# A change to a kernel

A Trainium2 kernel in Tile. Each change is traced through the code before it is run; then its result is given, and at the end why.

## The inputs

From the reference program:

~~~python
D_MODEL = 1024
BATCH = 1
SEQ = 256
DEPTH = 4
N_MIXERS = 3
N_LAYERS_A = (DEPTH + 2) // 3
N_LAYERS_B = (DEPTH + 1) // 3
N_LAYERS_C = DEPTH // 3
HEAD_DIM = 64
ROT_DIM = HEAD_DIM // 4
ROPE_THETA = 500000.0
NORM_EPS = 1e-6
NEG_INF = -1e30
Q_BLOCK = 128
DIFF_HEADS = D_MODEL // (2 * HEAD_DIM)
DIFF_QK_WIDTH = DIFF_HEADS * 2 * HEAD_DIM
DIFF_V_DIM = 2 * HEAD_DIM
DIFF_SUBLN_EPS = 1e-5
MOBA_HEADS = D_MODEL // HEAD_DIM
MOBA_BLOCK = 256
MOBA_TOPK = 3
NSA_HEADS = D_MODEL // HEAD_DIM
NSA_GROUPS = NSA_HEADS // 4
NSA_REP = NSA_HEADS // NSA_GROUPS
NSA_Q_BLOCK = 64
CMP_LEN = 32
CMP_STRIDE = 16
CMP_HIDDEN = 4 * HEAD_DIM
SLC_BLOCK = 64
SLC_TOPK = 16
WINDOW = 512
FORCED_SCORE = 1e9
NSA_KV_WIDTH = NSA_GROUPS * HEAD_DIM
NSA_IN_WIDTH = NSA_HEADS * HEAD_DIM + 6 * NSA_KV_WIDTH + 3 * NSA_HEADS
D_FF = 2816
kernel_name = "hybrid_diff_moba_nsa_macaron_trunk"
_drawn_inputs = setup_inputs
def setup_inputs(seed: int = 0) -> dict:
    key = jax.random.key(seed)
    ks = jax.random.split(key, 15)
    def nrm(k, shape):
        return jax.random.normal(k, shape, jnp.float32)
    def w(k, shape, fan_in):
        return nrm(k, shape) * fan_in ** -0.5
    return {
        "x": nrm(ks[0], (BATCH, SEQ, D_MODEL)),
        "norm_g": 1.0 + 0.05 * nrm(ks[1], (DEPTH, 6, D_MODEL)),
        "ffn_w_in": w(ks[2], (DEPTH, 2, D_MODEL, 2 * D_FF), D_MODEL),
        "ffn_w_out": w(ks[3], (DEPTH, 2, D_FF, D_MODEL), D_FF),
        "diff_w_in": w(ks[4], (N_LAYERS_A, D_MODEL, 3 * DIFF_QK_WIDTH), D_MODEL),
        "diff_w_out": w(ks[5], (N_LAYERS_A, DIFF_HEADS * DIFF_V_DIM, D_MODEL), DIFF_HEADS * DIFF_V_DIM),
        "diff_lambda": 0.1 * nrm(ks[6], (N_LAYERS_A, 4, HEAD_DIM)),
        "diff_subln": 1.0 + 0.05 * nrm(ks[7], (N_LAYERS_A, DIFF_V_DIM)),
        "moba_w_in": w(ks[8], (N_LAYERS_B, D_MODEL, 3 * MOBA_HEADS * HEAD_DIM), D_MODEL),
        "moba_w_out": w(ks[9], (N_LAYERS_B, MOBA_HEADS * HEAD_DIM, D_MODEL), MOBA_HEADS * HEAD_DIM),
        "nsa_w_in": w(ks[10], (N_LAYERS_C, D_MODEL, NSA_IN_WIDTH), D_MODEL),
        "nsa_w_out": w(ks[11], (N_LAYERS_C, NSA_HEADS * HEAD_DIM, D_MODEL), NSA_HEADS * HEAD_DIM),
        "nsa_cmp_pe": 0.2 * nrm(ks[12], (N_LAYERS_C, 2, CMP_LEN, HEAD_DIM)),
        "nsa_cmp_w1": w(ks[13], (N_LAYERS_C, 2, CMP_LEN * HEAD_DIM, CMP_HIDDEN), CMP_LEN * HEAD_DIM),
        "nsa_cmp_w2": w(ks[14], (N_LAYERS_C, 2, CMP_HIDDEN, HEAD_DIM), CMP_HIDDEN),
    }
def setup_inputs(seed=0):
    import zlib
    import numpy as np
    out = dict(_drawn_inputs(seed))
    spreads = {}
    factors = {}
    for name, (base, spread) in spreads.items():
        noise = np.random.default_rng([zlib.crc32(name.encode()), seed]).standard_normal(out[name].shape)
        drawn = base * np.exp(spread * noise) if base else spread * noise
        out[name] = jnp.asarray(drawn.astype(out[name].dtype))
    for name, factor in factors.items():
        out[name] = (out[name] * factor).astype(out[name].dtype)
    return out
~~~

## The kernel

This version passes the check below. Parts that the changes do not touch are left out, as marked.

~~~python
import math
from contextlib import ExitStack
import numpy as np
import concourse.bass as bass
import concourse.tile as tile
from concourse import mybir
F32 = mybir.dt.float32
F32R = mybir.dt.float32r
AF = mybir.ActivationFunctionType
ALU = mybir.AluOpType
AX = mybir.AxisListType
PSUM = bass.MemoryType.PSUM
P = 128
S = 256
NT = S // P
D = 1024
KD = D // P
DEPTH = 4
DH = 64
NPAIR = D // P
D_FF = 2816
ROT = 16
NORM_EPS = 1e-6
SUBLN_EPS = 1e-5
NEG = -1e30
SCALE = DH ** -0.5
NSA_IN = 2608
CMP_LEN = 32
CMP_STRIDE = 16
NC_CMP = S // CMP_STRIDE - 1
CMP_HID = 256
NGRP = 4
IN_NAMES = ["x", "norm_g", "ffn_w_in", "ffn_w_out", "diff_w_in", "diff_w_out", "diff_lambda",
            "diff_subln", "moba_w_in", "moba_w_out", "nsa_w_in", "nsa_w_out", "nsa_cmp_pe",
            "nsa_cmp_w1", "nsa_cmp_w2", "rope"]
class Trunk:
    def __init__(self, tc, ctx, a):
        self.tc, self.nc, self.a = tc, tc.nc, a
        pool = lambda name, bufs, **k: ctx.enter_context(tc.tile_pool(name=name, bufs=bufs, **k))
# ... lines 40 to 46 left out
        self.tp = pool("tp", 2, space=PSUM)
        self.yy = pool("yy", 4, space=PSUM)
# ... lines 49 to 51 left out
    def consts(self):
        nc, c = self.nc, self.const
        self.h = []
        for t in range(NT):
            h = c.tile([P, D], F32, name=f"h{t}")
            nc.sync.dma_start(h, self.a["x"][0, t * P:(t + 1) * P, :])
            self.h.append(h)
        self.ident = c.tile([P, P], F32, name="ident")
# ... lines 60 to 62 left out
        self.negh = c.tile([P, 1], F32, name="negh")
        nc.gpsimd.memset(self.negh, -0.5)
    def attn_consts(self):
        nc, c = self.nc, self.const
        self.mask = c.tile([P, S], F32, name="mask")
# ... lines 68 to 70 left out
        self.cmask = c.tile([P, NT, CMP_STRIDE], F32, name="cmask")
# ... lines 72 to 76 left out
        self.seen = c.tile([P, 1], F32, name="seen")
# ... lines 78 to 80 left out
        self.rope_t = c.tile([P, NT, 2 * ROT], F32, name="rope_t")
        nc.sync.dma_start(self.rope_t, self.a["rope"].rearrange("(t p) c -> p t c", p=P))
    def stat(self, n=1):
        self.n += 1
        return self.small.tile([P, n], F32, tag=f"st{n}", name=f"st{self.n}", bufs=8)
    def power(self, v, n=1):
        r = self.stat(n)
        src = self.negh if n == 1 else self.negh.to_broadcast([P, n])
        self.nc.gpsimd.tensor_tensor(r, v, src, op=ALU.pow)
        return r
    def unit(self, W, r0, nk, c0, w, home=None):
        nc = self.nc
        self.n += 1
        raw = self.raw.tile([P, nk, w], F32, tag="raw", name=f"raw{self.n}")
        nc.sync.dma_start(raw, W[r0:r0 + nk * P, c0:c0 + w].rearrange("(k p) n -> p k n", p=P))
        return self.split_unit(raw, nk, w, home or self.wt)
    def split_unit(self, raw, nk, w, home):
        nc = self.nc
        hi = home.tile([P, nk, w], F32R, tag="hi", name=f"hi{self.n}")
        lo = home.tile([P, nk, w], F32R, tag="lo", name=f"lo{self.n}")
        for k in (slice(0, nk // 2), slice(nk // 2, nk)):
            self.hilo(raw[:, k], hi[:, k], lo[:, k])
        return hi, lo, nk, w
    def product(self, out, x, units, first=True, last=True, cols=None):
        nc = self.nc
        steps = []
        for kt, (hi, lo, nk, w) in units:
            s = slice(0, w) if cols is None else cols
            for k in range(nk):
                steps += [(x[0][:, kt + k, :], hi[:, k, s]), (x[0][:, kt + k, :], lo[:, k, s]),
                          (x[1][:, kt + k, :], hi[:, k, s])]
        for i, (l, r) in enumerate(steps):
            nc.tensor.matmul(out, l, r, start=first and i == 0, stop=last and i == len(steps) - 1)
    def hilo(self, src, hi, lo):
        self.nc.scalar.copy(hi, src)
        self.nc.vector.tensor_tensor(lo, src, hi.bitcast(F32), op=ALU.subtract)
    def bcast_row(self, row, tag):
        self.n += 1
        g = self.work.tile([P, row.shape[-1]], F32, tag=tag, name=f"{tag}{self.n}")
        self.nc.sync.dma_start(g, row[None, :].to_broadcast([P, row.shape[-1]]))
        return g
    def halves(self):
        return [(b, slice(b * 512, b * 512 + 512)) for b in range(2)]
    def scaled(self, t, g):
        self.n += 1
        x = self.work.tile([P, D], F32, tag="xg", name=f"xg{self.n}", bufs=2)
        for _, s in self.halves():
            self.nc.vector.tensor_tensor(x[:, s], self.h[t][:, s], g[:, s], op=ALU.mult)
        return x
    def xturn(self, x, b, X):
        self.n += 1
        tp = self.tp.tile([P, 4, P], F32, tag="tp", name=f"tpx{self.n}")
        for k in range(4):
            self.nc.tensor.transpose(tp[:, k, :], x[:, (4 * b + k) * P:(4 * b + k + 1) * P], self.ident)
        self.hilo(tp, X[0][:, 4 * b:4 * b + 4, :], X[1][:, 4 * b:4 * b + 4, :])
    def xtiles(self):
        self.n += 1
        return [self.xp.tile([P, KD, P], F32R, tag=tag, name=f"{tag}{self.n}") for tag in ("xh", "xl")]
    def rms(self, t):
        return self.power(self.mean_square([self.h[t][:, s] for _, s in self.halves()], 1.0))
    def mean_square(self, parts, f):
        nc = self.nc
        v = None
        for x in parts:
            self.n += 1
            junk = self.work.tile([P, 512], F32, tag="junk", name=f"junk{self.n}")
# ... lines 147 to 155 left out
    def finish(self, t, y, gpost, half, x=None, gg=None):
# ... lines 157 to 160 left out
        X = None
        if x is not None:
            yx = self.work.tile([P, D], F32, tag="yg", name=f"yx{n}")
            X = self.xtiles()
            for b, s in self.halves():
                nc.vector.tensor_tensor(yx[:, s], y[b], gg[:, s], op=ALU.mult)
            for b, s in self.halves():
                nc.vector.scalar_tensor_tensor(x[:, s], yx[:, s], r, x[:, s], op0=ALU.mult, op1=ALU.add)
                self.xturn(x, b, X)
        yg = self.work.tile([P, D], F32, tag="yg", name=f"yg{n}")
        for b, s in self.halves():
            nc.vector.tensor_tensor(yg[:, s], y[b], gpost[:, s], op=ALU.mult)
        for b, s in self.halves():
            nc.vector.scalar_tensor_tensor(self.h[t][:, s], yg[:, s], r, self.h[t][:, s], op0=ALU.mult, op1=ALU.add)
        return X and (X, self.rms(t))
    def out_product(self, t, y, x, units, first, last):
        for _ in self.out_steps(y, x, units, first, last):
            pass
    def out_steps(self, y, x, units, first, last):
        nc = self.nc
        steps = [(kt + k, u, k) for kt, u in units for k in range(u[2])]
        for i, (kt, (hi, lo, _, _), k) in enumerate(steps):
            f, l = first and i == 0, last and i == len(steps) - 1
            for b in range(2):
                s = slice(b * 512, b * 512 + 512)
                nc.tensor.matmul(y[b], x[0][:, kt, :], hi[:, k, s], start=f, stop=False)
                nc.tensor.matmul(y[b], x[0][:, kt, :], lo[:, k, s], start=False, stop=False)
            for b in range(2):
                s = slice(b * 512, b * 512 + 512)
                nc.tensor.matmul(y[b], x[1][:, kt, :], hi[:, k, s], start=False, stop=l)
            yield
    def ybanks(self, t):
        self.n += 1
        return [self.yy.tile([P, 512], F32, tag="yy", name=f"y{self.n}_{t}_{b}") for b in range(2)]
    def ffn(self, l, f, X, ahead, end):
        nc = self.nc
        with self.tc.tile_pool(name=f"ffn{l}{f}", bufs=2, reuse_waits="tile") as pool, \
                self.tc.tile_pool(name=f"wo{l}{f}", bufs=3, reuse_waits="tile") as wo:
            w_in, w_out = self.a["ffn_w_in"][l, f], self.a["ffn_w_out"][l, f]
            chunks = [(c, min(512, D_FF - c)) for c in range(0, D_FF, 512)]
            y = [None, None]
            G = {}
            def in_units(c0, w):
                if w == 512:
                    return [(0, self.unit(w_in, 0, 4, c0, w)), (4, self.unit(w_in, 512, 4, c0, w))]
                return [(0, self.unit(w_in, 0, 8, c0, w))]
            def gate_up(j):
# ... lines 208 to 212 left out
                for which, t in order:
                    ps = self.mm.tile([P, 512], F32, tag="mm", name=f"ps{l}{f}_{j}_{which}{t}")
                    self.product(ps[:, :w], X[t][0], uu if which else ug)
                    if which == 0:
                        sl[t] = pool.tile([P, 512], F32, tag="sl", name=f"sl{l}{f}_{j}_{t}")
                        nc.scalar.activation(sl[t][:, :w], ps[:, :w], AF.Silu, scale=X[t][1])
                    else:
                        g = pool.tile([P, 512], F32, tag="g", name=f"g{l}{f}_{j}_{t}")
# ... lines 221 to 223 left out
            def turn(j, t):
                n = chunks[j][1] // P
                g = G.pop((j, t))
                tp = self.tp.tile([P, 4, P], F32, tag="tp", name=f"tpg{l}{f}_{j}_{t}")
                for k in range(n):
                    nc.tensor.transpose(tp[:, k, :], g[:, k * P:(k + 1) * P], self.ident)
                gh = pool.tile([P, 4, P], F32R, tag="gh", name=f"gh{l}{f}_{j}_{t}", bufs=3)
                gl = pool.tile([P, 4, P], F32R, tag="gl", name=f"gl{l}{f}_{j}_{t}", bufs=3)
                self.hilo(tp[:, :n], gh[:, :n], gl[:, :n])
                G[j, t] = (gh, gl)
            def out_units(j):
                c0, w = chunks[j]
                return [(k, self.unit(w_out, c0 + k * P, 2, 0, D, wo)) for k in range(0, w // P, 2)]
            def out(j, t, units):
                if y[t] is None:
                    y[t] = self.ybanks(t)
                self.out_product(t, y[t], G.pop((j, t)), units, j == 0, j == len(chunks) - 1)
            last = len(chunks) - 1
            for j in range(len(chunks)):
                gate_up(j)
                if j == last:
                    ahead()
                turn(j, 0)
# ... lines 247 to 249 left out
                turn(j, 1)
                if j == last:
                    u2 = out_units(j)
                    out(j, 0, u2)
                    end(0, y[0])
                if j:
                    out(j - 1, 1, u)
                if j == last:
                    out(j, 1, u2)
                    end(1, y[1])
    def attention(self, l, _, X, ahead, end):
        kind, j = l % 3, l // 3
        with self.tc.tile_pool(name=f"attn{l}", bufs=2, reuse_waits="tile") as pool:
            self.pool = pool
            self.qT = pool.tile([P, NPAIR, S], F32, name=f"qT{l}", bufs=1)
            self.kT = pool.tile([P, NPAIR, 2, S], F32, name=f"kT{l}", bufs=1)
            self.nc.gpsimd.memset(self.kT, 0.0)
            self.oT = []
            for t in range(NT):
                oh = pool.tile([P, KD, P], F32R, name=f"oh{l}_{t}", bufs=1)
                ol = pool.tile([P, KD, P], F32R, name=f"ol{l}_{t}", bufs=1)
                self.oT.append((oh, ol))
            w_out = self.a[("diff_w_out", "moba_w_out", "nsa_w_out")[kind]][j]
            units = {}
            y = [None, None]
            def load(k):
                units[k] = (k, self.unit(w_out, k * P, 2, 0, D))
            def out(t, ks, first, last):
                if y[t] is None:
                    pool, tag = ((self.mm, "mm"), (self.yy, "yy"))[t]
                    self.n += 1
                    y[t] = [pool.tile([P, 512], F32, tag=tag, name=f"y{self.n}_{t}_{b}") for b in range(2)]
                return self.out_steps(y[t], self.oT[t], [units[k] for k in ks], first, last)
            def early():
                load(0)
                load(2)
                yield
                for i, _ in enumerate(out(0, (0, 2), True, False)):
                    while i < 3 and ("o", i + 1) not in self.done:
                        yield
                    yield
            self.done = set()
            main, side, quota = getattr(self, ("diff", "moba", "nsa")[kind])(l, j, X, early)
            self.main = main
            for s, _ in enumerate(side):
                for _ in range(quota(s)):
                    next(main, None)
# ... lines 297 to 301 left out
            if kind == 0:
                self.drain(out(1, (0, 2), True, False))
                self.subln()
            self.drain(out(0, (4, 6), False, True))
            end(0, y[0])
            self.drain(out(1, (4, 6) if kind == 0 else (0, 2, 4, 6), kind != 0, True))
            end(1, y[1])
    def until(self, *marks):
        while not self.done.issuperset(marks):
            next(self.main)
    def drain(self, g):
        for _ in g:
            pass
    def chunk(self, W, X, c0, w, nk, take):
        units = []
        def load():
            units.extend((k, self.unit(W, k * P, nk, c0, w)) for k in range(0, KD, nk))
        def run(t):
            self.n += 1
            ps = self.mm.tile([P, 512], F32, tag="mm", name=f"pw{self.n}")
            yield from self.steps(ps[:, :w], X[t][0], units)
            self.flush(take(t, ps[:, :w]))
            yield
        return load, run
    def flush(self, later=None):
        if self.later:
            self.later()
        self.later = later
    def steps(self, out, x, units, first=True, last=True):
        nc = self.nc
        todo = [(kt + k, u, k) for kt, u in units for k in range(u[2])]
        for i, (kt, (hi, lo, _, w), k) in enumerate(todo):
            nc.tensor.matmul(out, x[0][:, kt, :], hi[:, k, :], start=first and i == 0, stop=False)
            nc.tensor.matmul(out, x[0][:, kt, :], lo[:, k, :], start=False, stop=False)
            nc.tensor.matmul(out, x[1][:, kt, :], hi[:, k, :], start=False, stop=last and i == len(todo) - 1)
            yield
    def natural(self, ps, r, heads, dup=1):
        self.n += 1
        x = self.pool.tile([P, heads, dup, DH], F32, tag="nat", name=f"nat{self.n}")
        src = ps.rearrange("p (h d) -> p h d", d=DH)
        for i in range(dup):
            self.nc.scalar.activation(x[:, :, i, :], src, AF.Copy, scale=r)
        return x
    def rope(self, x, t):
        g = self.nc.gpsimd
        n, half = x.shape[1], ROT // 2
        self.n += 1
        s = self.pool.tile([P, n, ROT], F32, tag="rot", name=f"rot{self.n}", bufs=1)
        tab = lambda a, b: self.rope_t[:, t, None, a:b].to_broadcast([P, n, b - a])
        g.tensor_tensor(s[:, :, :half], x[:, :, half:ROT], tab(ROT, ROT + half), op=ALU.mult)
        g.tensor_tensor(s[:, :, half:], x[:, :, :half], tab(ROT + half, 2 * ROT), op=ALU.mult)
        g.tensor_tensor(x[:, :, :ROT], x[:, :, :ROT], tab(0, ROT), op=ALU.mult)
        g.tensor_tensor(x[:, :, :ROT], x[:, :, :ROT], s, op=ALU.add)
    def flip(self, x):
        self.n += 1
        tp = self.tp.tile([P, 4, P], F32, tag="tp", name=f"tpf{self.n}")
        for k in range(4):
            self.nc.tensor.transpose(tp[:, k, :], x[:, k * P:(k + 1) * P], self.ident)
        return tp
    def take_q(self, c, X):
        def take(t, ps):
            x = self.natural(ps, X[t][1], 8)
            self.rope(x[:, :, 0, :], t)
            def later():
                tp = self.flip(x.rearrange("p h u d -> p (h u d)"))
                self.nc.scalar.copy(self.qT[:, 4 * c:4 * c + 4, t * P:(t + 1) * P], tp)
                self.done.add(("q", c, t))
            return later
        return take
    def put_k(self, x, i0, t):
        tp = self.flip(x)
        s = slice(t * P, (t + 1) * P)
        self.nc.vector.tensor_copy(self.kT[:DH, i0:i0 + 4, 0, s], tp[:DH])
        self.nc.scalar.copy(self.kT[DH:, i0:i0 + 4, 1, s], tp[DH:])
    def take_k(self, c, X):
        def take(t, ps):
            x = self.natural(ps, X[t][1], 8)
            self.rope(x[:, :, 0, :], t)
            def later():
                self.put_k(x.rearrange("p h u d -> p (h u d)"), 4 * c, t)
                self.done.add(("k", c, t))
            return later
        return take
    def scores(self, i, kt, t):
        nc = self.nc
        nk = P * (t + 1)
        self.n += 1
        ps = self.yy.tile([P, 2, nk], F32, tag="yy", name=f"sc{self.n}")
        nc.tensor.matmul(ps, self.qT[:, i, t * P:(t + 1) * P], self.kT[:, kt, :, :nk], start=True, stop=True)
        e = self.pool.tile([P, 2, nk], F32, tag=f"e{t}", name=f"e{self.n}", bufs=3)
        top, tot = self.stat(2), self.stat(2)
        for c in range(2):
            nc.vector.tensor_tensor_reduce(e[:, c, :], ps[:, c, :], self.mask[:, S - nk:], -SCALE, 3e38,
                                           op0=ALU.add, op1=ALU.min, accum_out=top[:, c:c + 1])
        for c in range(2):
            nc.scalar.activation(e[:, c, :], e[:, c, :], AF.Exp, scale=-1.0, bias=top[:, c:c + 1],
                                 accum_out=tot[:, c:c + 1])
        r = self.stat(2)
        nc.vector.reciprocal(r, tot)
        return e, tot, r
    def turned(self, a0, a1):
        nc = self.nc
        self.n += 1
        tp = self.tp.tile([P, 4, P], F32, tag="tp", name=f"tpp{self.n}")
        for b, x in enumerate((a0, a1[:, :P], a1[:, P:])):
            nc.tensor.transpose(tp[:, b, :], x, self.ident)
        aT = self.pool.tile([P, 3, P], F32, tag="aT", name=f"aT{self.n}", bufs=3)
        (nc.scalar.copy if self.n % 2 else nc.vector.tensor_copy)(aT, tp[:, :3, :])
        return aT
    def pipeline(self, jobs, lag=2):
        held = {}
        for s in range(len(jobs) + lag):
            if s >= lag:
                held[s - lag] = jobs[s - lag][1](held[s - lag])
            yield
            if s < len(jobs):
                held[s] = jobs[s][0]()
            yield
            if s >= lag:
                jobs[s - lag][2](held.pop(s - lag))
            yield
    def mix(self, i, kt, v, marks, vmarks=(), coef=None, first=True, last=True, more=None):
        nc = self.nc
        def begin():
            self.until(*marks)
            e = []
            for t in range(NT):
                p, _, r = self.scores(i, kt, t)
                if coef is not None:
                    nc.vector.tensor_tensor(r, r, coef[t], op=ALU.mult)
                for c in range(2):
                    nc.vector.tensor_scalar(p[:, c, :], p[:, c, :], r[:, c:c + 1], None, op0=ALU.mult)
                e.append(p)
            return e
        def turn(e):
            return [self.turned(e[0][:, c, :], e[1][:, c, :]) for c in range(2)]
        def end(aT):
            self.until(*vmarks)
            if first:
                self.n += 1
                self.o = self.yy.tile([P, S], F32, tag="yy", name=f"o{self.n}")
            o = self.o
            if more:
                more(o)
            for c in range(2):
                nc.tensor.matmul(o, v(0, c), aT[c][:, :2, :], start=first and c == 0, stop=False,
                                 skip_group_check=True)
                nc.tensor.matmul(o[:, P:], v(1, c), aT[c][:, 2, :], start=False, stop=last and c == 1,
                                 skip_group_check=True)
            if last:
                for t in range(NT):
                    oh, ol = self.oT[t]
                    self.hilo(o[:, t * P:(t + 1) * P], oh[:, i, :], ol[:, i, :])
                self.done.add(("o", i))
        return begin, turn, end
    def moba(self, l, j, X, early):
        nc = self.nc
        W = self.a["moba_w_in"][j]
        vz = self.pool.tile([P, NT, NPAIR, 3, DH], F32, name=f"vz{l}", bufs=1)
        nc.gpsimd.memset(vz, 0.0)
        def take_v(c):
            def take(t, ps):
                src = ps.rearrange("p (i e d) -> p i e d", e=2, d=DH)
                nc.scalar.activation(vz[:, t, 4 * c:4 * c + 4, 0:3:2, :], src, AF.Copy, scale=X[t][1])
                self.done.add(("v", c, t))
            return take
        def job(i):
            return self.mix(i, i, lambda kt, c: vz[:, kt, i, c:c + 2, :].rearrange("p u d -> p (u d)"),
                            *self.marks(i))
        return self.three(W, X, take_v, [job(i) for i in range(NPAIR)], early)
    def marks(self, i):
        c = i // 4
        return [(x, c, t) for x in "qk" for t in range(NT)], [("v", c, t) for t in range(NT)]
    def three(self, W, X, take_v, jobs, early):
        qkv = [[self.chunk(W, X, c * 512, 512, 4, self.take_q(c, X)),
                self.chunk(W, X, D + c * 512, 512, 4, self.take_k(c, X)),
                self.chunk(W, X, 2 * D + c * 512, 512, 4, take_v(c))] for c in range(2)]
        def main():
            (lq, q), (lk, k), (lv, v) = qkv[1]
            yield from q(0)
            lk()
            yield from q(1)
            yield from k(0)
            lv()
            yield from k(1)
            yield from v(0)
            yield from v(1)
            yield from early()
        (lq, q), (lk, k), (lv, v) = qkv[0]
        lq()
        lk()
        self.drain(q(0))
        self.drain(k(0))
        self.drain(q(1))
        lv()
        self.drain(k(1))
        self.drain(v(0))
        qkv[1][0][0]()
        self.drain(v(1))
        return main(), self.pipeline(jobs), lambda s: 3 + (s + 1) % 2 if s < 13 else 2 if s in (13, 16) else 1 if s < 21 else s % 2
    def diff(self, l, j, X, early):
        nc, pool = self.nc, self.pool
        W = self.a["diff_w_in"][j]
        init = 0.8 - 0.6 * math.exp(-0.3 * l)
        v = pool.tile([P, NT, D], F32, name=f"v{l}", bufs=1)
        lam = pool.tile([P, 2, 2, DH], F32, name=f"lam{l}", bufs=1)
        nc.sync.dma_start(lam, self.a["diff_lambda"][j].rearrange("(a b) d -> a b d", a=2)[None]
                          .to_broadcast([P, 2, 2, DH]))
        prod = pool.tile([P, 2, DH], F32, name=f"prod{l}", bufs=1)
        nc.vector.tensor_tensor(prod, lam[:, :, 0, :], lam[:, :, 1, :], op=ALU.mult)
        ex = self.stat(2)
        nc.vector.tensor_reduce(ex, prod, op=ALU.add, axis=AX.X)
        nc.scalar.activation(ex, ex, AF.Exp)
        nlam = pool.tile([P, 1], F32, name=f"nlam{l}", bufs=1)
        nc.vector.tensor_scalar(nlam, ex[:, 1:2], ex[:, 0:1], -init, op0=ALU.subtract, op1=ALU.add)
        gsub = pool.tile([P, 1], F32, name=f"gsub{l}", bufs=1)
        nc.sync.dma_start(gsub, self.a["diff_subln"][j][:, None])
        gs = pool.tile([P, 1], F32, name=f"gs{l}", bufs=1)
        nc.vector.tensor_scalar(gs, gsub, 1.0 - init, None, op0=ALU.mult)
        ready, r0 = [], {}
        def take_v(c):
            def take(t, ps):
                nc.scalar.activation(v[:, t, c * 512:(c + 1) * 512], ps, AF.Copy, scale=X[t][1])
                self.done.add(("v", c, t))
            return take
        def subln():
            while ready:
                i, on = ready.pop(0)
                tp = self.flip(on.rearrange("p t h d -> p (t h d)"))
                for t in range(NT):
                    oh, ol = self.oT[t]
                    src = tp[:, 2 * t:2 * t + 2, :]
                    nc.scalar.activation(oh[:, i:i + 2, :], src, AF.Copy, scale=gs)
                    nc.vector.scalar_tensor_tensor(ol[:, i:i + 2, :], src, gs, oh[:, i:i + 2, :].bitcast(F32),
                                                   op0=ALU.mult, op1=ALU.subtract)
                self.done.update((("o", i), ("o", i + 1)))
        self.subln = subln
        def job(i):
            marks, vmarks = self.marks(i)
            def begin():
                self.until(*marks)
                if i % 2 == 0:
                    self.n += 1
                    self.r0 = self.small.tile([P, 4], F32, tag="r0", name=f"r0{self.n}")
                r0[i] = self.r0
                a = []
                for t in range(NT):
                    e, tot, r = self.scores(i, i, t)
                    c = 2 * t + i % 2
                    nc.vector.tensor_copy(self.r0[:, c:c + 1], r[:, 0:1])
                    f = self.stat()
                    nc.vector.scalar_tensor_tensor(f, r[:, 1:2], nlam, tot[:, 0:1], op0=ALU.mult, op1=ALU.mult)
                    nc.vector.scalar_tensor_tensor(e[:, 0, :], e[:, 1, :], f, e[:, 0, :],
                                                   op0=ALU.mult, op1=ALU.add)
                    a.append(e[:, 0, :])
                return a
            def turn(a):
                if i % 2:
                    subln()
                return self.turned(*a)
            def end(aT):
                self.until(*vmarks)
                s = i % 2
                if s == 0:
                    self.n += 1
                    self.o = self.yy.tile([P, NT, 2, P], F32, tag="yy", name=f"o{self.n}")
                o, vs = self.o, slice(i * P, (i + 1) * P)
                nc.tensor.matmul(o[:, 0, s, :], aT[:, 0, :], v[:, 0, vs], start=True, stop=True)
                nc.tensor.matmul(o[:, 1, s, :], aT[:, 1, :], v[:, 0, vs], start=True, stop=False)
                nc.tensor.matmul(o[:, 1, s, :], aT[:, 2, :], v[:, 1, vs], start=False, stop=True)
                if s == 0:
                    return
                self.n += 1
                o4 = o.rearrange("p t h d -> p (t h) d")
                ssq, ms = self.stat(4), self.stat(4)
                junk = self.work.tile([P, 512], F32, tag="junk", name=f"junks{self.n}")
                for k in range(4):
                    nc.scalar.activation(junk[:, :P], o4[:, k, :], AF.Square, accum_out=ssq[:, k:k + 1])
                for k in range(2):
                    nc.vector.tensor_tensor(ssq, ssq, r0[i], op=ALU.mult)
                nc.vector.tensor_scalar(ms, ssq, 1.0 / P, SUBLN_EPS, op0=ALU.mult, op1=ALU.add)
                r = self.power(ms, 4)
                nc.vector.tensor_tensor(r, r, r0[i], op=ALU.mult)
                on = pool.tile([P, NT, 2, P], F32, tag="on", name=f"on{self.n}", bufs=1)
                nc.vector.tensor_tensor(on.rearrange("p t h d -> p (t h) d"), o4,
                                        r[:, :, None].to_broadcast([P, 4, P]), op=ALU.mult)
                ready.append((i - 1, on))
            return begin, turn, end
        return self.three(W, X, take_v, [job(i) for i in range(NPAIR)], early)
    def nsa(self, l, j, X, early):
        nc, pool, a = self.nc, self.pool, self.a
        W = a["nsa_w_in"][j]
        kc0, ks0, kw0 = D, D + 512, D + 1024
        nb = CMP_STRIDE
        vz = pool.tile([P, NT, 2, 2 * NGRP + 1, DH], F32, name=f"vz{l}", bufs=1)
        nc.gpsimd.memset(vz, 0.0)
        gates = pool.tile([P, NT, 3, 2 * NPAIR], F32, name=f"gates{l}", bufs=1)
        kc = self.work.tile([P, NGRP, S], F32, tag="xg", name=f"kc{l}", bufs=2)
        vc = self.work.tile([P, NGRP, S], F32, tag="yg", name=f"vc{l}")
        for x in (kc, vc):
            nc.gpsimd.memset(x[DH:, :, S - nb:], 0.0)
        def blocks(dst, x, t):
            tp = self.flip(x.rearrange("p h u d -> p (h u d)"))
            n = P - nb
            nc.vector.tensor_copy(dst[:DH, :, t * P:(t + 1) * P], tp[:DH])
            if t == 0:
                nc.scalar.copy(dst[DH:, :, :n], tp[DH:, :, nb:])
            else:
                nc.scalar.copy(dst[DH:, :, n:n + P], tp[DH:])
        def turning(ps, t):
            x = self.natural(ps, X[t][1], NGRP, 2)
            for u in range(2):
                self.rope(x[:, :, u, :], t)
            return x
        def values(branch, t, ps):
            src = ps.rearrange("p (g d) -> p g d", d=DH)
            nc.scalar.activation(vz[:, t, branch, 1::2, :], src, AF.Copy, scale=X[t][1])
        def take_c(t, ps):
            k = turning(ps[:, :256], t)
            v = self.natural(ps[:, 256:], X[t][1], NGRP, 2)
            def later():
                blocks(kc, k, t)
                blocks(vc, v, t)
            return later
        def take_k(branch, t, ps):
            x = turning(ps, t)
            return lambda: self.put_k(x.rearrange("p h u d -> p (h u d)"), branch * NGRP, t)
        def take_s(t, ps):
            values(0, t, ps[:, 256:])
            return take_k(0, t, ps[:, :256])
        def take_w(t, ps):
            values(1, t, ps[:, :256])
            nr = self.stat()
            nc.vector.tensor_scalar(nr, X[t][1], -1.0, None, op0=ALU.mult)
            gt = gates[:, t].rearrange("p c h -> p h c")
            nc.scalar.activation(gt, ps[:, 256:].rearrange("p (h c) -> p h c", c=3), AF.Exp, scale=nr)
            gt = gates[:, t]
            nc.vector.tensor_scalar(gt, gt, 1.0, None, op0=ALU.add)
            nc.vector.reciprocal(gt, gt)
            if t == 0:
                nc.vector.tensor_scalar(gt[:, 0], gt[:, 0], self.seen, None, op0=ALU.mult)
        lc, pc = self.chunk(W, X, kc0, 512, 4, take_c)
        ls, ps = self.chunk(W, X, ks0, 512, 4, take_s)
        lq, pq = self.chunk(W, X, 0, 512, 4, self.take_q(0, X))
        lk, pk = self.chunk(W, X, kw0, 256, 8, lambda t, p: take_k(1, t, p))
        lw, pw = self.chunk(W, X, kw0 + 256, 304, 4, take_w)
        lr, pr = self.chunk(W, X, 512, 512, 4, self.take_q(1, X))
# ... lines 649 to 672 left out
        def compressed(g0):
            es = []
            for t in range(NT):
                self.n += 1
                ps = self.yy.tile([P, 4, 2, 2 * nb], F32, tag="yy", name=f"pc{self.n}")
                for k in range(4):
                    i = 2 * g0 + k
                    nc.tensor.matmul(ps[:, k], self.qT[:, i, t * P:(t + 1) * P], kcb[:, i // 2],
                                     start=True, stop=True)
                e = pool.tile([P, 8, 2 * nb], F32, tag="ec", name=f"ec{self.n}")
                nc.gpsimd.memset(e, 0.0)
                s = e[:, :, :nb]
                nc.vector.tensor_tensor(s, ps[:, :, :, :nb].rearrange("p a b n -> p (a b) n"),
                                        self.cmask[:, t, None, :].to_broadcast([P, 8, nb]), op=ALU.add)
                top, tot, r = self.stat(8), self.stat(8), self.stat(8)
                nc.vector.tensor_reduce(top, s, op=ALU.max, axis=AX.X)
                nc.vector.tensor_tensor(s, s, top[:, :, None].to_broadcast([P, 8, nb]), op=ALU.subtract)
                nc.scalar.activation(s, s, AF.Exp, scale=SCALE)
                nc.vector.tensor_reduce(tot, s, op=ALU.add, axis=AX.X)
                nc.vector.reciprocal(r, tot)
                nc.vector.tensor_tensor(r, r, gates[:, t, 0, 4 * g0:4 * g0 + 8], op=ALU.mult)
                nc.vector.tensor_tensor(s, s, r[:, :, None].to_broadcast([P, 8, nb]), op=ALU.mult)
                es.append(e)
            return es
        def comp_turn(es):
            pT = self.work.tile([P, 2, S], F32, tag="junk", name=f"pT{self.n}")
            for t, e in enumerate(es):
                self.n += 1
                tp = self.tp.tile([P, 4, P], F32, tag="tp", name=f"tpc{self.n}")
                for g in range(2):
                    nc.tensor.transpose(tp[:, g, :], e[:, 4 * g:4 * g + 4, :].rearrange("p r n -> p (r n)"), self.ident)
                nc.scalar.copy(pT[:, :, t * P:(t + 1) * P], tp[:, :2, :])
            return pT
        def job(i, b):
            g = i // 2
            def v(kt, c):
                return vz[:, kt, b, 2 * g + 1 - c:2 * g + 3 - c, :].rearrange("p u d -> p (u d)")
            def more(o):
                nc.tensor.matmul(o, vcb[:, g, i % 2, :], comp[g // 2][:, g % 2, :], start=False, stop=False,
                                 skip_group_check=True)
            coef = [gates[:, t, 1 + b, 2 * i:2 * i + 2] for t in range(NT)]
            begin, turn, end = self.mix(i, NGRP * b + g, v, [("q", i // 4, t) for t in range(NT)], (), coef,
                                        b == 0, b == 1, more if b == 1 else None)
            half, at = i // 4, (i % 4, b)
            def begin2():
                if at == (0, 0):
                    self.until(*[("q", half, t) for t in range(NT)])
                    comp[half] = compressed(2 * half)
                return begin()
            def turn2(e):
                if at == (0, 1):
                    comp[half] = comp_turn(comp[half])
                return turn(e)
            return begin2, turn2, end
        def main():
            yield from pr(0)
            yield from pr(1)
            self.flush()
            yield
            yield from early()
        jobs = [job(i, b) for i in range(NPAIR) for b in range(2)]
        return main(), self.pipeline(jobs), lambda s: s % 4 != 3 if s < 25 else s >= 30 and s % 5 == 0
    def cmp_blocks(self, l, j, kc, vc):
        nc, a = self.nc, self.a
        nb = CMP_STRIDE
        self.n += 1
        raw = self.raw.tile([P, 2048], F32, tag="raw", name=f"room{self.n}")
# ... lines 740 to 751 left out
        tp = self.tp.tile([P, 4, P], F32, tag="tp", name=f"tppe{l}")
        for c in range(2):
            nc.tensor.transpose(tp[:, c, :nb], pe[:, c].rearrange("l u d -> l (u d)"), self.ident[:nb, :nb])
        nc.vector.tensor_copy(peT, tp[:, :2, :nb])
        for c, x in enumerate((kc, vc)):
            x = x.rearrange("p g (n l) -> p (g n) l", l=nb)
            nc.vector.tensor_tensor(x, x, peT[:, c, None, :].to_broadcast([P, NGRP * nb, nb]), op=ALU.add)
            x = x.rearrange("p m l -> p l m")
            m = slice(c * DH, (c + 1) * DH)
            for u, (xh, xl) in enumerate(self.oT):
                self.hilo(x[:, 8 * u:8 * u + 8, :], xh[:, :, m], xl[:, :, m])
        return room
    def cmp_load(self, j, c, room):
        nc = self.nc
        W1 = self.a["nsa_cmp_w1"][j, c].rearrange("(u l d) f -> u d l f", u=2, d=DH)
        units = []
        for k in range(0, CMP_STRIDE, 8):
            self.n += 1
            raw = self.raw.tile([P, 8, CMP_HID], F32, tag="raw", name=f"raw{self.n}")
            for u in range(2):
                nc.sync.dma_start(raw[u * DH:(u + 1) * DH], W1[u, :, k:k + 8, :])
            units.append(self.split_unit(raw, 8, CMP_HID, self.wt))
        room["w1", c] = units
    def cmp_hidden(self, c, room):
        nc = self.nc
        self.n += 1
        ps = self.mm.tile([P, 512], F32, tag="mm", name=f"psh{self.n}")
        for u in range(2):
            self.drain(self.steps(ps[:, :CMP_HID], self.oT[u], [(0, room["w1", c][u])], u == 0, u == 1))
        self.flush()
        s = slice(c * DH, (c + 1) * DH)
        hid, e = room["hid"][s], room["e"][s]
        nc.scalar.activation(e, ps[s, :CMP_HID], AF.Exp, scale=-1.0)
        nc.vector.tensor_scalar(e, e, 1.0, None, op0=ALU.add)
        nc.vector.reciprocal(e, e)
        nc.vector.tensor_tensor(hid, ps[s, :CMP_HID], e, op=ALU.mult)
    def cmp_turn(self, l, room):
        nc, nb = self.nc, CMP_STRIDE
        hid, hk = room["hid"], room["hk"]
        tp = self.tp.tile([P, 4, P], F32, tag="tp", name=f"tph{l}")
        hv = self.work.tile([P, 2, NGRP, 4, 2 * nb], F32, tag="xg", name=f"hv{l}", bufs=2)
        nc.gpsimd.memset(hv, 0.0)
        for k in range(2):
            nc.tensor.transpose(tp[:, k, :], hid[:, k * P:(k + 1) * P], self.ident)
        nc.scalar.copy(hk, tp[:, :2, :DH])
        for k in range(2):
            for r in range(4):
                nc.vector.tensor_copy(hv[:, k, :, r, :nb], tp[:, k, DH:].rearrange("p (g n) -> p g n", n=nb))
        room["hv"] = hv
    def cmp_out(self, l, room):
        nc, nb = self.nc, CMP_STRIDE
        w2, hk, hv = room["w2"], room["hk"], room["hv"]
        kcb = self.pool.tile([P, NGRP, 2, 2 * nb], F32, name=f"kcb{l}", bufs=1)
        vcb = self.work.tile([P, NGRP, 2, P], F32, tag="yg", name=f"vcb{l}")
        nc.gpsimd.memset(kcb, 0.0)
        nc.gpsimd.memset(vcb, 0.0)
        ps = self.yy.tile([P, NGRP, nb], F32, tag="yy", name=f"pk{l}")
        for k in range(2):
            nc.tensor.matmul(ps, w2[:, 0, k].rearrange("p u d -> p (u d)"), hk[:, k, :], start=k == 0, stop=k == 1)
        nc.vector.tensor_copy(kcb[:DH, :, 0, :nb], ps[:DH])
        nc.vector.tensor_copy(kcb[DH:, :, 1, :nb], ps[DH:])
        ps = self.yy.tile([P, NGRP, P], F32, tag="yy", name=f"pv{l}")
        for g in range(NGRP):
            for k in range(2):
                nc.tensor.matmul(ps[:, g, :], hv[:, k, g].rearrange("p r n -> p (r n)"),
                                 w2[:, 1, k].rearrange("p u d -> p (u d)"), start=k == 0, stop=k == 1)
        for r in range(4):
            p, d = slice(32 * r, 32 * r + 32), slice(r % 2 * DH, r % 2 * DH + DH)
            nc.vector.tensor_copy(vcb[p, :, r // 2, d], ps[p, :, d])
        return kcb, vcb
    def run(self, phases):
        a = self.a
        def pre(i):
            l, kind, f = phases[i]
            return self.bcast_row(a["norm_g"][l, {("ffn", 0): 0, ("attn", 0): 2, ("ffn", 1): 4}[kind, f]], "gpre")
        g = pre(0)
        X = [None, None]
# ... lines 829 to 833 left out
        for i, (l, kind, f) in enumerate(phases):
# ... lines 835 to 839 left out
            def ahead():
                nonlocal gg
                if not last:
                    gg = pre(i + 1)
                    for t in range(NT):
                        xs[t] = self.scaled(t, gg)
                    self.nc.vector.tensor_tensor(gg, gg, gpost, op=ALU.mult)
            def end(t, y):
                after[t] = self.finish(t, y, gpost, kind == "ffn", xs[t], gg)
                if last:
                    self.nc.sync.dma_start(a["out"][0, t * P:(t + 1) * P, :], self.h[t])
            (self.ffn if kind == "ffn" else self.attention)(l, f, list(X), ahead, end)
            X = after
PHASES = [(l, k, f) for l in range(DEPTH) for k, f in (("ffn", 0), ("attn", 0), ("ffn", 1))]
def rope_table():
    half = ROT // 2
    inv = np.float32(500000.0) ** (-np.arange(half, dtype=np.float32) / np.float32(half))
    ang = np.arange(S, dtype=np.float32)[:, None] * inv[None, :]
    c, s = np.cos(ang), np.sin(ang)
    return np.concatenate([c, c, -s, s], axis=1).astype(np.float32)
def program(tc, args, phases=PHASES):
    with ExitStack() as ctx:
        tr = Trunk(tc, ctx, args)
        if any(k == "attn" for _, k, _ in phases):
            tr.attn_consts()
        tr.run(phases)
def kernel(**inputs):
# ... lines 867 to 870 left out
    for name in IN_NAMES:
        v = rope_table() if name == "rope" else np.ascontiguousarray(inputs[name])
        arrays[f"in_{name}"] = v
        args[name] = nc.dram_tensor(f"in_{name}", v.shape, mybir.dt.from_np(v.dtype), kind="ExternalInput").ap()
    args["out"] = nc.dram_tensor("out", (1, S, D), F32, kind="ExternalOutput").ap()
# ... lines 876 to 880 left out
~~~

## The check

Each version is built for the chip and then run in the instruction-level simulator with its race detector on. The run must end, and the outputs must be finite and agree with the reference within bounds. A version can fail by a data race, a semaphore race, a deadlock, NaN or inf, wrong values, a read of memory that it has not written, or a refusal by the build. The simulator fills memory that was never written with NaN and refuses most reads of bytes that still belong to an earlier tile. Tile gives a tile its slot at its first write; tiles of one tag take their slots in the order in which the code first writes them, while other ready work may be reordered; a deadlock over slots is found when the kernel is built.

## Change 1, to the kernel above

~~~diff
--- before.py
+++ after.py
@@ -262,8 +262,7 @@
         with self.tc.tile_pool(name=f"attn{l}", bufs=2, reuse_waits="tile") as pool:
             self.pool = pool
             self.qT = pool.tile([P, NPAIR, S], F32, name=f"qT{l}", bufs=1)
-            self.kT = pool.tile([P, NPAIR, 2, S], F32, name=f"kT{l}", bufs=1)
-            self.nc.gpsimd.memset(self.kT, 0.0)
+            self.kT = pool.tile([P, NPAIR, S], F32, name=f"kT{l}", bufs=1)
             self.oT = []
             for t in range(NT):
                 oh = pool.tile([P, KD, P], F32R, name=f"oh{l}_{t}", bufs=1)
@@ -371,8 +370,7 @@
     def put_k(self, x, i0, t):
         tp = self.flip(x)
         s = slice(t * P, (t + 1) * P)
-        self.nc.vector.tensor_copy(self.kT[:DH, i0:i0 + 4, 0, s], tp[:DH])
-        self.nc.scalar.copy(self.kT[DH:, i0:i0 + 4, 1, s], tp[DH:])
+        self.nc.vector.tensor_copy(self.kT[:, i0:i0 + 4, s], tp)
     def take_k(self, c, X):
         def take(t, ps):
             x = self.natural(ps, X[t][1], 8)
@@ -382,23 +380,32 @@
                 self.done.add(("k", c, t))
             return later
         return take
-    def scores(self, i, kt, t):
-        nc = self.nc
-        nk = P * (t + 1)
-        self.n += 1
-        ps = self.yy.tile([P, 2, nk], F32, tag="yy", name=f"sc{self.n}")
-        nc.tensor.matmul(ps, self.qT[:, i, t * P:(t + 1) * P], self.kT[:, kt, :, :nk], start=True, stop=True)
-        e = self.pool.tile([P, 2, nk], F32, tag=f"e{t}", name=f"e{self.n}", bufs=3)
-        top, tot = self.stat(2), self.stat(2)
-        for c in range(2):
-            nc.vector.tensor_tensor_reduce(e[:, c, :], ps[:, c, :], self.mask[:, S - nk:], -SCALE, 3e38,
-                                           op0=ALU.add, op1=ALU.min, accum_out=top[:, c:c + 1])
-        for c in range(2):
-            nc.scalar.activation(e[:, c, :], e[:, c, :], AF.Exp, scale=-1.0, bias=top[:, c:c + 1],
-                                 accum_out=tot[:, c:c + 1])
-        r = self.stat(2)
-        nc.vector.reciprocal(r, tot)
-        return e, tot, r
+    def scores(self, i, kt):
+        nc = self.nc
+        self.n += 1
+        n = self.n
+        ps = [self.yy.tile([P, 3 * P], F32, tag="yy", name=f"sc{n}_{c}") for c in range(2)]
+        cols = (slice(0, P), slice(P, 3 * P))
+        for t in range(NT):
+            for c in range(2):
+                d = slice(c * DH, (c + 1) * DH)
+                nc.tensor.matmul(ps[c][:, cols[t]], self.qT[d, i, t * P:(t + 1) * P], self.kT[d, kt, :P * (t + 1)],
+                                 start=True, stop=True)
+        parts = []
+        for t in range(NT):
+            nk = P * (t + 1)
+            e = self.pool.tile([P, 2, nk], F32, tag=f"e{t}", name=f"e{n}_{t}", bufs=3)
+            top, tot = self.stat(2), self.stat(2)
+            for c in range(2):
+                nc.vector.tensor_tensor_reduce(e[:, c, :], ps[c][:, cols[t]], self.mask[:, S - nk:], -SCALE, 3e38,
+                                               op0=ALU.add, op1=ALU.min, accum_out=top[:, c:c + 1])
+            for c in range(2):
+                nc.scalar.activation(e[:, c, :], e[:, c, :], AF.Exp, scale=-1.0, bias=top[:, c:c + 1],
+                                     accum_out=tot[:, c:c + 1])
+            r = self.stat(2)
+            nc.vector.reciprocal(r, tot)
+            parts.append((e, tot, r))
+        return parts
     def turned(self, a0, a1):
         nc = self.nc
         self.n += 1
@@ -425,8 +432,7 @@
         def begin():
             self.until(*marks)
             e = []
-            for t in range(NT):
-                p, _, r = self.scores(i, kt, t)
+            for t, (p, _, r) in enumerate(self.scores(i, kt)):
                 if coef is not None:
                     nc.vector.tensor_tensor(r, r, coef[t], op=ALU.mult)
                 for c in range(2):
@@ -444,9 +450,10 @@
             if more:
                 more(o)
             for c in range(2):
-                nc.tensor.matmul(o, v(0, c), aT[c][:, :2, :], start=first and c == 0, stop=False,
+                nc.tensor.matmul(o[c * DH:(c + 1) * DH, :], v(0, c), aT[c][:, :2, :], start=first, stop=False,
                                  skip_group_check=True)
-                nc.tensor.matmul(o[:, P:], v(1, c), aT[c][:, 2, :], start=False, stop=last and c == 1,
+            for c in range(2):
+                nc.tensor.matmul(o[c * DH:(c + 1) * DH, P:], v(1, c), aT[c][:, 2, :], start=False, stop=last,
                                  skip_group_check=True)
             if last:
                 for t in range(NT):
@@ -457,17 +464,14 @@
     def moba(self, l, j, X, early):
         nc = self.nc
         W = self.a["moba_w_in"][j]
-        vz = self.pool.tile([P, NT, NPAIR, 3, DH], F32, name=f"vz{l}", bufs=1)
-        nc.gpsimd.memset(vz, 0.0)
+        v = self.pool.tile([P, NT, D], F32, name=f"v{l}", bufs=1)
         def take_v(c):
             def take(t, ps):
-                src = ps.rearrange("p (i e d) -> p i e d", e=2, d=DH)
-                nc.scalar.activation(vz[:, t, 4 * c:4 * c + 4, 0:3:2, :], src, AF.Copy, scale=X[t][1])
+                nc.scalar.activation(v[:, t, c * 512:(c + 1) * 512], ps, AF.Copy, scale=X[t][1])
                 self.done.add(("v", c, t))
             return take
         def job(i):
-            return self.mix(i, i, lambda kt, c: vz[:, kt, i, c:c + 2, :].rearrange("p u d -> p (u d)"),
-                            *self.marks(i))
+            return self.mix(i, i, lambda kt, c: v[:, kt, (2 * i + c) * DH:(2 * i + c + 1) * DH], *self.marks(i))
         return self.three(W, X, take_v, [job(i) for i in range(NPAIR)], early)
     def marks(self, i):
         c = i // 4
@@ -545,8 +549,7 @@
                     self.r0 = self.small.tile([P, 4], F32, tag="r0", name=f"r0{self.n}")
                 r0[i] = self.r0
                 a = []
-                for t in range(NT):
-                    e, tot, r = self.scores(i, i, t)
+                for t, (e, tot, r) in enumerate(self.scores(i, i)):
                     c = 2 * t + i % 2
                     nc.vector.tensor_copy(self.r0[:, c:c + 1], r[:, 0:1])
                     f = self.stat()
@@ -593,8 +596,7 @@
         W = a["nsa_w_in"][j]
         kc0, ks0, kw0 = D, D + 512, D + 1024
         nb = CMP_STRIDE
-        vz = pool.tile([P, NT, 2, 2 * NGRP + 1, DH], F32, name=f"vz{l}", bufs=1)
-        nc.gpsimd.memset(vz, 0.0)
+        vz = pool.tile([P, NT, 2, NGRP, DH], F32, name=f"vz{l}", bufs=1)
         gates = pool.tile([P, NT, 3, 2 * NPAIR], F32, name=f"gates{l}", bufs=1)
         kc = self.work.tile([P, NGRP, S], F32, tag="xg", name=f"kc{l}", bufs=2)
         vc = self.work.tile([P, NGRP, S], F32, tag="yg", name=f"vc{l}")
@@ -615,7 +617,7 @@
             return x
         def values(branch, t, ps):
             src = ps.rearrange("p (g d) -> p g d", d=DH)
-            nc.scalar.activation(vz[:, t, branch, 1::2, :], src, AF.Copy, scale=X[t][1])
+            nc.scalar.activation(vz[:, t, branch, :, :], src, AF.Copy, scale=X[t][1])
         def take_c(t, ps):
             k = turning(ps[:, :256], t)
             v = self.natural(ps[:, 256:], X[t][1], NGRP, 2)
@@ -706,7 +708,7 @@
         def job(i, b):
             g = i // 2
             def v(kt, c):
-                return vz[:, kt, b, 2 * g + 1 - c:2 * g + 3 - c, :].rearrange("p u d -> p (u d)")
+                return vz[:, kt, b, g, :]
             def more(o):
                 nc.tensor.matmul(o, vcb[:, g, i % 2, :], comp[g // 2][:, g % 2, :], start=False, stop=False,
                                  skip_group_check=True)
~~~

### Trace

1. Hunks in order.
 - attention: `kT` goes from [P, 8, 2, 256] to [P, 8, 256], and its memset goes.
 - `put_k`: one VectorE copy replaces a VectorE and a ScalarE copy.
 - `scores`: two `yy` tiles of [P, 384] serve both t, with four K=64 matmuls; it returns a list. Tags touched: `yy`, `e0`, `e1`, `st2`.
 - `mix.begin`: loops over that list.
 - `mix.end`: outputs split into partition halves of `o`, with `start=first` on each half.
 - moba: `v` [P, 2, 1024] replaces `vz`, memset gone.
 - diff: loops over the list.
 - nsa: `vz` [P, 2, 2, 4, 64], memset gone; `values` and `v(kt, c)` are re-indexed.

2. Is every byte of `kT` that is read also written, now that the memset is gone? `self.kT[:, i0:i0 + 4, s]` takes `tp` [128, 4, 128], the same shape. In moba and diff, c=0,1 give i0=0,4 and t=0,1 give columns 0:128 and 128:256, so all 8 x 256 columns are filled on 128 partitions. In nsa i0 is branch*4, again 0 and 4. Readers use `self.kT[d, kt, :P * (t + 1)]`. In `three`, the marks ("k", c, t) are added inside `later` after `put_k`, and `until(*marks)` covers both t. The nsa order of k chunks is partly left out (649 to 672), but the old `begin` also read both t of each kt there, and zeros would have made its scores wrong. Every read column has a writer.

3. Do the contents match? Old c=0 held rows 0:64 of the pair with zeros below, and c=1 the reverse. A product over 128 rows with zeros equals a product over 64 rows. New: d=0:64 for c=0, 64:128 for c=1, on both `qT` and `kT`. For nsa `natural(..., NGRP, 2)` duplicates k, so rows 64:128 hold the same group's key. Same scores.

4. Are the K=64 matmuls legal? Both operands start at partition 0 or 64, which are row-tile starts; M=128, N=128 or 256; the output starts at partition 0. The second output occupies bytes 512 to 1536 of a 2048-byte bank. One bank each.

5. Do two row tiles write one bank at once? The Trainium skill's PSUM page says different row tiles may not access one bank together, and nothing in hardware guards that. Issue order: t0c0 to ps[0], t0c1 to ps[1], t1c0 to ps[0], t1c1 to ps[1]. ps[0] receives only row tile 0 and ps[1] only row tile 64. They are two live tiles, each padded to its own bank. The next holder of a bank must wait for the VectorE reads that release it, and those follow the matmuls. No shared bank.

6. Does the second `start=True` in ps[c] harm the first region? t0 is a closed single-matmul group in columns 0:128. The t1 start clears bits, not data, and writes 128:384. Nothing accumulates later. The t0 data stay.

7. Can VectorE read the t=0 columns while TensorE writes t=1 columns of the same bank? The code emits all four matmuls before the first `tensor_tensor_reduce`. Dependencies are tracked per bank inside a tensor, so the read of ps[0][:, 0:128] also waits for t1c0. Only VectorE reads ps. Ordered.

8. Does `yy` with 4 slots deadlock when each begin takes two? Stage order is turn(s-2), begin(s), end(s-2). s=2: sc, sc, then o(0). diff s=3: sc, sc while o is live, 3 slots; end(1) finishes o. s=4: sc, sc; if slots rotate, the second one lands where o was, and o's readers were emitted at s=3. In nsa the same pairing holds for b=0,1; `compressed` adds two tiles at jobs 0 and 8, before a new o exists. The last stages begin no new scores. `early` uses `mm`; y[1] takes two `yy` after the pipeline in the printed lines. First writes go c=0 then c=1, the order of the list. No wait points forward.

9. `st2`, bufs=8: one scores call now makes top0, tot0, r0, top1, tot1, r1 before the caller reads tot0 and r0. Six are live at most, below eight. The next job's third tile needs a slot whose readers came earlier in the code. `e0` and `e1` have 3: at begin(s), e(s-1) and e(s) are live and e(s-2) has just been transposed. Enough.

10. mix.end, moba, i=0: `v(0, 0)` is [128, 64], output o[0:64, 0:256]; `v(0, 1)` goes to o[64:128, 0:256]. Column tiles 0 and 64, all rows used. Does the second start erase the first half's bits? The zero region is bank x written quadrants: c=0 covers quadrants 0 and 1, c=1 covers 2 and 3. Each half keeps its bits. Then v(1, c) adds in columns 128:256 with start=False. Different column tiles may share a bank on disjoint partitions, and all these matmuls use the one full row tile.

11. nsa across branches: b=0 starts both halves, setting bits on all 256 columns of all four quadrants. b=1: `more(o)` writes 128 partitions with start=False and adds everywhere; then four half writes add. MATMULs complete in program order, so the overlap of full and half writes is ordered. The `stop=last` on both final writes has no hardware effect, and group checking is skipped as before.

12. Values indexing. moba old slots: e=0 at slot 0, e=1 at slot 2; c:c+2 gives (v0, 0) and (0, v1). New slice (2i+c)*64 picks head 2i+c: i=7, c=1 gives 960:1024. nsa old odd slots 2g+1 are groups; both c carried group g, placed in half c. New `vz[:, kt, b, g, :]` carries the same. The write [128, 4, 64] matches `src`. Last index g=3 is within 4.

13. Who writes `v` before its read? take_v(c) covers 512 columns per t, and `until(*vmarks)` waits for ("v", i//4, t). For nsa `values` writes branches 0 and 1 for each t; its drains sit in the left-out lines, but the earlier version needed the same data at those points. Closed as far as printed.

14. `put_k` moves one copy off ScalarE: VectorE reads a whole [128, 4, 128] PSUM tile into SBUF, one PSUM input, fp32. `take_k`'s caller is unchanged. All callers of `scores`, in mix and diff, use the new signature. SBUF shrinks in `kT` and `vz`.

15. Weighing: no fault found. The riskiest new accesses are the two `start` matmuls into halves of one bank in `mix.end`, closed by the quadrant-wise zero region with halves starting at 0 and 64, and the paired row tiles in `scores`, closed by separate `ps[c]` banks. What remains is left-out lines. The expectation is a pass.

Verdict before the run: it passes the check (chance of passing: 90 in 100).

### Result

The version passed the check.

## Why change 1 passed

A near version failed with a data race:

~~~text
PsumBankConflict: PSUM bank conflict (core 0): PE WRITE(sc129_1883) and the earlier PE WRITE(sc129_1883) both use PSUM bank 4, partitions 0-31, and nothing orders them: the earlier instruction is PE instruction #1089 and engine PE is only synchronized with PE instructions through #1048. PSUM collision: two Tensor Engine matmuls from different row tiles (stationary operands at SBUF partitions 0 and 64, tiling mode 64x128) write the same PSUM bank quadrant (partitions 0-127 and 0-127) without ordering. The PE array runs different row tiles of one tiling mode concurrently; on trn2 this is NRT error 1004 (PSUM_COLLISION) at 4 or more fp32 columns per matmul and silently wrong sums at 1-2 columns [cut]
~~~

From that version to this one (the hunks that bear on the fault; 2 others are left out):

~~~diff
--- before.py
+++ after.py
@@ -381,23 +381,30 @@
             return later
         return take
-    def scores(self, i, kt, t):
-        nc = self.nc
-        nk = P * (t + 1)
-        self.n += 1
-        ps = self.yy.tile([P, 2, nk], F32, tag="yy", name=f"sc{self.n}")
-        for c in range(2):
-            d = slice(c * DH, (c + 1) * DH)
-            nc.tensor.matmul(ps[:, c, :], self.qT[d, i, t * P:(t + 1) * P], self.kT[d, kt, :nk], start=True, stop=True)
-        e = self.pool.tile([P, 2, nk], F32, tag=f"e{t}", name=f"e{self.n}", bufs=3)
-        top, tot = self.stat(2), self.stat(2)
-        for c in range(2):
-            nc.vector.tensor_tensor_reduce(e[:, c, :], ps[:, c, :], self.mask[:, S - nk:], -SCALE, 3e38,
-                                           op0=ALU.add, op1=ALU.min, accum_out=top[:, c:c + 1])
-        for c in range(2):
-            nc.scalar.activation(e[:, c, :], e[:, c, :], AF.Exp, scale=-1.0, bias=top[:, c:c + 1],
-                                 accum_out=tot[:, c:c + 1])
-        r = self.stat(2)
-        nc.vector.reciprocal(r, tot)
-        return e, tot, r
+    def scores(self, i, kt):
+        nc = self.nc
+        self.n += 1
+        n = self.n
+        ps = [self.yy.tile([P, 3 * P], F32, tag="yy", name=f"sc{n}_{c}") for c in range(2)]
+        cols = (slice(0, P), slice(P, 3 * P))
+        for t in range(NT):
+            for c in range(2):
+                d = slice(c * DH, (c + 1) * DH)
+                nc.tensor.matmul(ps[c][:, cols[t]], self.qT[d, i, t * P:(t + 1) * P], self.kT[d, kt, :P * (t + 1)],
+                                 start=True, stop=True)
+        parts = []
+        for t in range(NT):
+            nk = P * (t + 1)
+            e = self.pool.tile([P, 2, nk], F32, tag=f"e{t}", name=f"e{n}_{t}", bufs=3)
+            top, tot = self.stat(2), self.stat(2)
+            for c in range(2):
+                nc.vector.tensor_tensor_reduce(e[:, c, :], ps[c][:, cols[t]], self.mask[:, S - nk:], -SCALE, 3e38,
+                                               op0=ALU.add, op1=ALU.min, accum_out=top[:, c:c + 1])
+            for c in range(2):
+                nc.scalar.activation(e[:, c, :], e[:, c, :], AF.Exp, scale=-1.0, bias=top[:, c:c + 1],
+                                     accum_out=tot[:, c:c + 1])
+            r = self.stat(2)
+            nc.vector.reciprocal(r, tot)
+            parts.append((e, tot, r))
+        return parts
     def turned(self, a0, a1):
         nc = self.nc
~~~

The easiest place to break was `scores`. Its matmuls now contract 64 rows, with `d = slice(c * DH, (c + 1) * DH)`, so c=0 runs in the row tile at partition 0 and c=1 in the one at 64.

The near version sent both into one tile: `nc.tensor.matmul(ps[:, c, :], ...)` on a `[P, 2, nk]` tile, which is one bank even at nk=256 (2048 bytes). The message names the tensor `sc129_1883` for both PE writes, in bank 4, with operands at partitions 0 and 64 in mode 64x128. PE queue order did not count as ordering.

The passing version separates the banks by c, not by t: `ps = [self.yy.tile([P, 3 * P], ...) for c in range(2)]`, written as `ps[c][:, cols[t]]`. Each bank receives two matmuls of a single row tile, 128 and 256 columns, 1536 bytes. The second `start=True` clears only written-bits, and the first region is already complete.

The deciding rule stands in the message and in the Trainium skill's PSUM page: different row tiles may not access one bank at the same time, while different column tiles may, on disjoint partitions. The latter covers the halves of `o` in `mix.end`: K=128, one row tile, quadrants 0-1 and 2-3. By those rules the chip should be safe too; not run there.

The trace in hindsight. The forecast was right. Step 5 decided it: it asked whether two row tiles meet in one bank and closed the question with the separate `ps[c]` tiles, which is exactly what the near version lacked. Step 6 closed the second `start` in each bank, and steps 10 and 11 closed the half-bank starts by quadrant.

The slot count in step 8 recounts correctly: two, two, two plus `o`, two, two over four slots, with the last `sc` landing where `o` was.

Steps 2 and 13 rested partly on left-out nsa lines for the order of writers before readers. The pass settles those doubts, and the slot doubt of step 8, for the simulated build.

To carry over. When a zero-padded matmul is split into K=64 products at SBUF partitions 0 and 64, check that each row tile writes its own PSUM bank, or that a wait or an explicit drain orders their writes to one bank quadrant; disjoint columns and PE queue order are not enough. Splitting the output by partition halves with full K is a column split and may share a bank.
